# A change to a kernel

A Trainium2 kernel in raw Bass. Each change is traced through the code before it is run; then its result is given, and at the end why.

## The inputs

From the reference program:

~~~python
D_MODEL = 1024
BATCH = 1
SEQ = 256
DEPTH = 2
N_A_LAYERS = DEPTH // 2
N_B_LAYERS = DEPTH - N_A_LAYERS
HG_HEADS = 8
HG_DK = D_MODEL // HG_HEADS
HG_DV = D_MODEL // HG_HEADS
HG_KEY = HG_HEADS * HG_DK
HG_VAL = HG_HEADS * HG_DV
HG_CHUNK = 64
ATT_HEADS = 8
ATT_HD = D_MODEL // ATT_HEADS
ATT_SCALE = ATT_HD ** -0.5
MOBA_BLOCK = 256
MOBA_TOPK = 3
Q_CHUNK = 16
NUM_BUCKETS = 32
MAX_DISTANCE = 1024
N_GROUPS = 4
EXPERTS_PER_GROUP = 8
N_EXPERTS = N_GROUPS * EXPERTS_PER_GROUP
EXPERT_TOPK = 2
EXPERT_FF = D_MODEL // 2
ROW_BLOCK = 128
EPS = 1e-6
kernel_name = 'hgrn2_moba_yoco_hmoe'
_drawn_inputs = setup_inputs
def setup_inputs(seed: int = 0) -> dict:
    key = jax.random.key(seed)
    ks = jax.random.split(key, 24)
    def nrm(k, shape, scale):
        return jax.random.normal(k, shape, jnp.float32) * scale
    res = (2.0 * DEPTH) ** -0.5
    return {
        'x': nrm(ks[0], (BATCH, SEQ, D_MODEL), 1.0),
        'mix_norm': 1.0 + nrm(ks[1], (DEPTH, D_MODEL), 0.05),
        'ffn_norm': 1.0 + nrm(ks[2], (DEPTH, D_MODEL), 0.05),
        'hg_w_in': nrm(ks[3], (N_A_LAYERS, D_MODEL, 2 * HG_KEY + 2 * HG_VAL), D_MODEL ** -0.5),
        'hg_lb': nrm(ks[4], (N_A_LAYERS + 1, HG_KEY), 0.5),
        'hg_o_norm': 1.0 + nrm(ks[5], (N_A_LAYERS, HG_DV), 0.05),
        'hg_w_out': nrm(ks[6], (N_A_LAYERS, HG_VAL, D_MODEL), HG_VAL ** -0.5 * res),
        'kv_norm': 1.0 + nrm(ks[7], (D_MODEL,), 0.05),
        'w_kv': nrm(ks[8], (D_MODEL, 2 * ATT_HEADS * ATT_HD), D_MODEL ** -0.5),
        'k_norm': 1.0 + nrm(ks[9], (ATT_HD,), 0.05),
        'att_w_q': nrm(ks[10], (N_B_LAYERS, D_MODEL, ATT_HEADS * ATT_HD), D_MODEL ** -0.5),
        'q_norm': 1.0 + nrm(ks[11], (N_B_LAYERS, ATT_HD), 0.05),
        'att_w_o': nrm(ks[12], (N_B_LAYERS, ATT_HEADS * ATT_HD, D_MODEL), (ATT_HEADS * ATT_HD) ** -0.5 * res),
        'rel_bias': nrm(ks[13], (NUM_BUCKETS, ATT_HEADS), 0.5),
        'moe_w_group': nrm(ks[14], (DEPTH, D_MODEL, N_GROUPS), D_MODEL ** -0.5),
        'moe_b_group': nrm(ks[15], (DEPTH, N_GROUPS), 0.01),
        'moe_w_expert': nrm(ks[16], (DEPTH, D_MODEL, N_EXPERTS), D_MODEL ** -0.5),
        'moe_b_expert': nrm(ks[17], (DEPTH, N_EXPERTS), 0.01),
        'moe_w_in': nrm(ks[18], (DEPTH, N_EXPERTS, D_MODEL, 2 * EXPERT_FF), D_MODEL ** -0.5),
        'moe_w_out': nrm(ks[19], (DEPTH, N_EXPERTS, EXPERT_FF, D_MODEL), EXPERT_FF ** -0.5 * res),
    }
def setup_inputs(seed=0):
    import zlib
    import numpy as np
    out = dict(_drawn_inputs(seed))
    spreads = {}
    factors = {'kv_norm': 4.582,
     'k_norm': 8.0,
     'q_norm': 5.829,
     'moe_b_group': 6.703,
     'moe_b_expert': 5.332}
    for name, (base, spread) in spreads.items():
        noise = np.random.default_rng([zlib.crc32(name.encode()), seed]).standard_normal(out[name].shape)
        drawn = base * np.exp(spread * noise) if base else spread * noise
        out[name] = __import__('jax').numpy.asarray(drawn.astype(out[name].dtype))
    for name, factor in factors.items():
        out[name] = (out[name] * factor).astype(out[name].dtype)
    return out
~~~

## The kernel

This version passes the check below. Parts that the changes do not touch are left out, as marked.

~~~python
import concourse.bass as bass
from concourse import mybir
from contextlib import ExitStack
FP32 = mybir.dt.float32
I32 = mybir.dt.int32
U8 = mybir.dt.uint8
ALU = mybir.AluOpType
ACT = mybir.ActivationFunctionType
AX = mybir.AxisListType
P = 128
T = 256
TT = T // P
D = 1024
KD = D // P
H = 8
LEVELS = 7
NG, EG = 4, 8
E = NG * EG
FF = 512
KF = FF // P
EPS = 1e-6
QSCALE = float(P) ** -0.5
BLK = 64
CAP = 64
PAIRS = E // 2
RING = 8
UN = 4
ITERS = PAIRS // UN
TURNS = 6 * UN // RING
MIX0, MOE0 = 0, 10
MIX1 = MOE0 + 6 * PAIRS - 2
MOE1 = MIX1 + 8
MOE = [MOE0, MOE1]
NR = 3 * P
XR = 16
(POW_MIX0, _, POW_O, _, POW_FFN0, _, POW_MIX1, _, POW_K, POW_Q, POW_FFN1, _) = range(1, 13)
def build(nc, x, mix_norm, ffn_norm, hg_w_in, hg_lb, hg_o_norm, hg_w_out, kv_norm, w_kv, k_norm,
          att_w_q, q_norm, att_w_o, rel_bias, moe_w_group, moe_b_group, moe_w_expert, moe_b_expert,
          moe_w_in, moe_w_out, c_ident, c_before, c_masks, c_slot, c_prio, c_bucket, c_future, out):
    with ExitStack() as ctx:
        def sb(name, shape, dt=FP32):
            return ctx.enter_context(nc.sbuf_tensor(name, shape, dt))
        def sem(name):
            return ctx.enter_context(nc.semaphore(name))
        ctx.enter_context(nc.allow_non_contiguous_dma(reason="small vectors spread over partitions"))
        ps = ctx.enter_context(nc.psum_tensor("ps", [P, 8, 512], FP32))
        bias_dram = nc.dram_tensor("bias_scratch", (H, P * (NR + 1)), FP32, kind="Internal").ap()
        ring = sb("ring", [P, RING, 4096])
        xs = sb("xs", [P, TT, D])
        ident = sb("ident", [P, P])
        before = sb("before", [P, P])
# ... lines 52 to 61 left out
        br = sb("br", [P, 2, NG + E])
        ms = sb("ms", [P, 18])
        rstd = sb("rstd", [P, 18])
        mhalf = sb("mhalf", [P, 18])
        nmax = sb("nmax", [P, H, 2])
# ... lines 67 to 71 left out
        work = sb("work", [P, 8, 2048])
        def region(i, k=1):
            return work[:, i:i + k, :].rearrange("p r n -> p (r n)")
        hT = region(0).rearrange("p (k t) -> p k t", t=T)
        f_all = region(1)
        ks_all = region(2)
        qp_all = region(3)
        sdiag = region(4).rearrange("p (b t) -> p b t", t=P)
        scross = region(5)[:, 0:1024].rearrange("p (h t) -> p h t", t=P)
        t_odd = region(5)[:, 1024:2048]
        v_all = region(6).rearrange("p (a n) -> p a n", n=D)
        gate = region(7).rearrange("p (a n) -> p a n", n=D)
        xn = region(5).rearrange("p (a n) -> p a n", n=D)
        osq = region(0).rearrange("p (a n) -> p a n", n=D)
        og = region(2).rearrange("p (a n) -> p a n", n=D)
        oT = region(5).rearrange("p (k t) -> p k t", t=T)
        hkvT = hT
        hqT = region(1).rearrange("p (k t) -> p k t", t=T)
        kn = region(2).rearrange("p (a n) -> p a n", n=D)
        qn = region(3).rearrange("p (a n) -> p a n", n=D)
        kT = region(4).rearrange("p (h t) -> p h t", t=T)
        qT = region(5).rearrange("p (h t) -> p h t", t=T)
        bias = region(7).rearrange("p (h s) -> p h s", s=T)
        prob = region(2, 2)[:, 0:H * NR].rearrange("p (h s) -> p h s", s=NR)
        probT = region(0, 2)[:, 0:H * NR].rearrange("p (h s) -> p h s", s=NR)
        hn = region(0).rearrange("p (a n) -> p a n", n=D)
        hrT = region(1).rearrange("p (k t) -> p k t", t=T)
# ... lines 99 to 130 left out
        dv = sem("dve_step")
        ms_ready, rstd_ready = sem("ms_ready"), sem("rstd_ready")
        x_added = sem("residual_added")
        up_part_in, down_part_in = sem("last_up_first_half_in"), sem("last_down_first_half_in")
# ... lines 135 to 138 left out
        f_done, f_exp, k_ready, q_done, q_ready = (sem(n) for n in ("f_done", "f_exp", "k_ready", "q_done", "q_ready"))
        lev_done, upd_ready, pred_done = sem("level_done"), sem("level_operands"), sem("level_scores")
        vg_done, v_ready, g_exp, gate_ready = (sem(n) for n in ("vg_done", "v_ready", "g_exp", "gate_ready"))
        cross_ready = sem("cross_ready")
        o_done, osq_done, og_ready = sem("o_done"), sem("osq_done"), sem("og_ready")
# ... lines 144 to 165 left out
        def chunk(c):
            return ring[:, c % RING, :]
        def in_extra(r, it):
            return is_int(it, 0) and r in (RING, RING + 1)
        def last_pair(it, u):
            return is_int(it, ITERS - 1) and u == UN - 1
        def ring_chunk(layer, r, it):
            return MOE[layer] + r - (0 if is_int(it, 0) and r < RING else 2)
        def gate_or_up(layer, r, it):
            c = extra[r - RING] if in_extra(r, it) else chunk(ring_chunk(layer, r, it))
            return c.rearrange("p (k n) -> p k n", n=512)
        def up_view(c):
            return chunk(c).rearrange("p (k n) -> p k n", n=512)
        def down_view(c):
            return chunk(c).rearrange("p (k n) -> p k n", n=D)
        def over_pairs(eng, body):
            body(0)
            with eng.Fori(1, ITERS - 1) as it:
                body(it)
            body(ITERS - 1)
        def is_int(v, n):
            return type(v) is int and v == n
        block = ctx.enter_context(nc.Block())
        @block.sync
        def _(sp):
# ... lines 191 to 195 left out
            def expert_read(layer, r, it=0):
                q = layer * PAIRS + r // 6
                if r % 6 < 4:
                    return up_done, it * (2 * UN) + (2 * q + 1 + r % 6 // 2)
                return down_done, it * (2 * UN) + (2 * q + 2)
            def read(c):
                if c >= MOE1:
                    return expert_read(1, c - MOE1 + 2)
                if c >= MIX1:
                    return ((kq_done, 2), (kq_done, 4), (kq_done, 6), (kq_done, 8), (av_done, 2), (av_done, 4),
                            (pr_done, 7), (pr_done, 8))[c - MIX1]
                if c >= MOE0:
                    return expert_read(0, c - MOE0 + 2)
                return ((f_done, 2), (f_done, 4), (q_done, 2), (q_done, 4), (vg_done, 2), (vg_done, 4), (vg_done, 6),
                        (vg_done, 8), (pr_done, 3), (pr_done, 4))[c]
            def load(c, dst, src):
                if c >= RING:
                    sp.wait_ge(*read(c - RING))
                sp.dma_start(dst, src).then_inc(loaded[c % RING], 16)
            def load_expert(layer, r, dst, src, it):
                c = ring_chunk(layer, r, it)
                if in_extra(r, it):
                    if layer == 0:
                        sp.wait_ge(o_done, TT)
                        if r == RING:
                            sp.wait_ge(og_ready, 2 * TT)
                    elif r == RING:
                        sp.wait_ge(pv_done, 4)
                        sp.wait_ge(mx_ready, H)
                    else:
                        sp.wait_ge(sc_done, H)
                        sp.wait_ge(pt_done, H)
                    sp.dma_start(dst, src).then_inc(extra_in[r - RING], 16)
                    return
                if is_int(it, 0) and r < RING:
                    sp.wait_ge(*read(c - RING))
# ... lines 232 to 236 left out
            def cols(w, j):
                return w[:, j * 512:(j + 1) * 512].rearrange("(k p) n -> p k n", p=P)
# ... lines 239 to 263 left out
            for j in range(2):
                load(MIX0 + 8 + j, up_view(MIX0 + 8 + j), cols(hg_w_out[0], j))
            def expert_chunk(layer, j, e, copy, c):
                if j < 4:
                    copy(up_view(c), cols(moe_w_in[layer, e], j // 2))
                else:
                    copy(down_view(c), moe_w_out[layer, e].rearrange("(k p) n -> p k n", p=P))
            def experts(layer):
                def load_next(r, it):
                    if in_extra(r, it):
                        load_expert(layer, r, gate_or_up(layer, r, it), cols(moe_w_in[layer, 2 + r % 2], 1), it)
                    else:
                        expert_chunk(layer, r % 6, it * (2 * UN) + (2 * (r // 6) + r % 2),
                                     lambda dst, src: load_expert(layer, r, dst, src, it), ring_chunk(layer, r, it))
                def body(it):
                    order = list(range(6 * UN))
                    if is_int(it, 0):
                        order = order[0:6] + [9, 8] + order[6:8] + order[10:]
                    if is_int(it, ITERS - 1):
                        order = order[:-4]
                    for r in order:
                        load_next(r, it)
                    if is_int(it, ITERS - 1):
                        load_last(it)
# ... lines 288 to 307 left out
            def over(layer):
# ... lines 309 to 311 left out
                with sp.If(n > 1):
                    sp.wait_ge(down_done, 2 * (layer + 1) * PAIRS)
                    with sp.Fori(1, n) as b:
                        with sp.Fori(0, PAIRS) as q:
                            sp.wait_ge(s["x"], b * PAIRS + q - (PAIRS - 1))
                            for j in range(6):
                                expert_chunk(layer, j, q * 2 + j % 2,
                                             lambda dst, src: sp.dma_start(dst, src).then_inc(s["w"], 16), j)
                    sp.wait_ge(s["end"], 1)
            experts(0)
# ... lines 322 to 333 left out
        def _(pool):
            pool.memset(ones[:], 1.0).then_inc(setup, 1)
            pool.memset(mhalf[:], -0.5).then_inc(setup, 1)
            pool.wait_ge(setup, 2)
            def root(i, c0, c1):
                pool.wait_ge(ms_ready, i)
                pool.tensor_tensor(rstd[:, c0:c1], ms[:, c0:c1], mhalf[:, c0:c1], ALU.pow).then_inc(rstd_ready, 1)
            def roots(i, n):
                for a in range(TT):
                    root(i + a, a * n, (a + 1) * n)
            pool.memset(region(4), 0.0).then_inc(setup, 1)
            roots(POW_MIX0, 1)
            pool.wait_ge(rb_ready, 1)
            pool.dma_start(bias_dram.rearrange("h (p n) -> h p n", p=P)[:, :, 0:NR],
                           brow.unsqueeze(1).to_broadcast([H, P, NR])).then_inc(biasout, 16)
            roots(POW_O, H)
            roots(POW_FFN0, 1)
            pool.wait_ge(biasout, 16)
            pool.wait_ge(up_done, 4)
            pool.dma_start(bias, bass.AP(bias_dram.tensor, P - 1, [[NR, P], [P * (NR + 1), H], [1, T]])).then_inc(biasload, 16)
            for a in range(TT):
                root(POW_MIX1 + a, XR + a, XR + a + 1)
            root(POW_K, 0, TT * H)
            root(POW_Q, 0, TT * H)
            roots(POW_FFN1, 1)
        @block.scalar
        def _(act):
            def transposed(n, a, bank, dsts):
                act.wait_ge(nt_done, 2 * n + 2)
                ts = slice(a * P, (a + 1) * P)
                for dst, w in dsts:
                    src = ps[:, bank + 1, :].rearrange("p (k t) -> p k t", t=P)
                    for j in range(4):
                        i = act.activation(dst[:, 4 + j, ts], src[:, j, :], ACT.Copy, scale=wcol[:, w, 4 + j:5 + j])
                    i.then_inc(hT_act, 1)
# ... lines 369 to 376 left out
            for hp in range(4):
                act.wait_ge(q_done, hp + 1)
                act.activation(qp_all[:, hp * 512:(hp + 1) * 512], ps[:, 4 + hp, :], ACT.Copy,
                               scale=QSCALE).then_inc(q_ready, 1)
            act.wait_ge(biasout, 16)
            for i in range(4):
                act.wait_ge(vg_done, i + 1)
                act.activation(gate[:, i % 2, (i // 2) * 512:(i // 2 + 1) * 512], ps[:, 4 + i, :], ACT.Exp,
                               scale=-1.0).then_inc(g_exp, 1)
            for i in range(4):
                act.wait_ge(vg_done, 5 + i)
                act.copy(v_all[:, i % 2, (i // 2) * 512:(i // 2 + 1) * 512], ps[:, 4 + i, :]).then_inc(v_ready, 1)
            act.wait_ge(lev_done, 9)
            act.wait_ge(upd_ready, 8)
            act.copy(scross, ps[:, 0:2, :].rearrange("p b (h t) -> p (b h) t", t=P)).then_inc(cross_ready, 1)
            for a in range(TT):
                act.wait_ge(o_done, a + 1)
                act.activation(osq[:, a, :], ps[:, 4 + 2 * a:6 + 2 * a, :].rearrange("p b n -> p (b n)"),
                               ACT.Square).then_inc(osq_done, 1)
            def oT_tile(n, a, dst):
                for b in range(2):
                    act.wait_ge(ot_done, 2 * n + b + 1)
                    act.copy(dst[:, 4 * b:4 * b + 4, a * P:(a + 1) * P],
                             ps[:, 2 * a + b, :].rearrange("p (k t) -> p k t", t=P)).then_inc(oT_ready, 1)
            for a in range(TT):
                oT_tile(a, a, oT)
            def weighted_columns(layer, buf, half, bank):
                for k in range(4):
                    i = act.activation(xgT[:, buf, 4 * half + k, :], ps[:, bank, k * P:(k + 1) * P], ACT.Copy,
                                       scale=wcol[:, 3 + layer, 4 * half + k:4 * half + k + 1])
                return i
            def over(layer):
# ... lines 409 to 411 left out
                with act.If(n > 1):
                    with act.Fori(1, n) as b:
                        with act.Fori(0, PAIRS) as q:
# ... lines 415 to 417 left out
                            weighted_columns(layer, 0, 1, 5)
                            act.copy(spread, ps[:, 0, 0:T]).then_inc(s["xg"], 1)
                            act.wait_ge(s["up"], v)
                            act.activation(en, ps[:, 6, :], ACT.Exp, scale=-1.0).then_inc(s["exp"], 1)
                            act.wait_ge(s["y"], v)
                            act.copy(y, ps[:, 6:8, :].rearrange("p b n -> p (b n)")).then_inc(s["ye"], 1)
                    act.wait_ge(s["end"], 1)
            def moe(layer):
# ... lines 426 to 432 left out
                def gathered(it, u, half):
                    q = P0 + u
                    act.wait_ge(gat_done, it * (2 * UN) + (2 * q + half + 1))
                    if not (type(it) is int and it * UN + q < 2):
                        act.wait_ge(up_done, it * (2 * UN) + 2 * (q - 1))
                    bank = 7 if is_int(it, 0) and u == 0 and half else 4
                    weighted_columns(layer, u % 2, half, bank).then_inc(xg_ready, 1)
                def body(it):
                    for u in range(UN):
# ... lines 442 to 450 left out
                        for half in range(2):
                            act.wait_ge(down_done, it * (2 * UN) + (2 * q + 1 + half))
                            if not (type(it) is int and it * UN + q < 1):
                                act.wait_ge(c_done, it * (2 * UN) + 2 * q)
                            act.copy(y[:, half * 512:(half + 1) * 512], ps[:, 6 + half, :]).then_inc(y_ready, 1)
                gathered(0, 0, 0)
                gathered(0, 0, 1)
# ... lines 458 to 462 left out
            for i in range(8):
# ... lines 464 to 466 left out
                if i < TT:
                    act.wait_ge(rstd_ready, POW_MIX1 + a)
                act.activation(dst[:, a, half * 512:(half + 1) * 512], ps[:, (i // 4) * 4 + 2 * a + half, :],
                               ACT.Square, scale=rstd[:, XR + a:XR + a + 1]).then_inc(sq_done, 1)
            def heads_T(i0, dst, w):
                for b in range(4):
                    act.wait_ge(tkq_done, i0 + b + 1)
                    act.activation(dst[:, 2 * b:2 * b + 2, :], ps[:, i0 + b, :].rearrange("p (k t) -> p k t", t=T),
                                   ACT.Copy, scale=kqcol[:, w:w + 1]).then_inc(kqT_ready, 1)
            def att_v(i):
                act.wait_ge(av_done, i + 1)
                act.activation(v_all[:, i % 2, (i // 2) * 512:(i // 2 + 1) * 512], ps[:, i, :], ACT.Copy,
                               scale=rstd[:, XR + i % 2:XR + i % 2 + 1]).then_inc(av_ready, 1)
            def head_exp(h):
                act.wait_ge(mx_ready, h + 1)
                act.activation(prob[:, h, 0:P], prob[:, h, 0:P], ACT.Exp, bias=nmax[:, h, 0:1],
                               accum_out=esum[:, h, 0:1])
                act.activation(prob[:, h, P:NR], prob[:, h, P:NR], ACT.Exp, bias=nmax[:, h, 1:2],
                               accum_out=esum[:, h, 1:2]).then_inc(ex_done, 1)
            def prob_T(h):
                act.wait_ge(pt_done, h + 1)
                act.copy(probT[:, h, :], ps[:, 4 + h % 4, 0:NR]).then_inc(pT_ready, 1)
            def heads_o(b):
                act.wait_ge(pv_done, b + 1)
                act.copy(oT[:, 2 * b:2 * b + 2, :], ps[:, b, :].rearrange("p (k t) -> p k t", t=T))\
                   .then_inc(oT_ready, 1)
            heads_T(0, kT, 0)
# ... lines 494 to 505 left out
            prob_T(6)
            prob_T(7)
            for b in range(1, 4):
                heads_o(b)
            moe(1)
        @block.vector
        def _(dve):
            steps = [0]
            def link(ins):
                steps[0] += 1
                ins.then_inc(dv, 1)
                dve.wait_ge(dv, steps[0])
            def rms(i, c0, c1, width, meanwhile=lambda: None):
                dve.tensor_scalar(ms[:, c0:c1], ms[:, c0:c1], 1.0 / width, EPS, ALU.mult, ALU.add)\
                   .then_inc(ms_ready, 1)
                meanwhile()
                dve.wait_ge(rstd_ready, i)
            def transposed(n, a, bank, dsts):
                dve.wait_ge(nt_done, 2 * n + 1)
                ts = slice(a * P, (a + 1) * P)
                for dst, w in dsts:
                    src = ps[:, bank, :].rearrange("p (k t) -> p k t", t=P)
                    dve.tensor_tensor(dst[:, 0:4, ts], src, wcol[:, w, 0:4].unsqueeze(2).to_broadcast([P, 4, P]),
                                      ALU.mult).then_inc(hT_dve, 1)
            def norm(i, dst, a, meanwhile=lambda: None):
                link(dve.tensor_tensor_reduce(out=dst[:, a, :], in0=xs[:, a, :], in1=xs[:, a, :], scale=1.0,
                                              scalar=0.0, op0=ALU.mult, op1=ALU.add, accum_out=ms[:, a:a + 1]))
                rms(i + a, a, a + 1, D, meanwhile)
                dve.tensor_scalar(dst[:, a, :], xs[:, a, :], rstd[:, a:a + 1], None, ALU.mult).then_inc(xn_ready, 1)
            def add_projection(n, a, half):
                dve.wait_ge(pr_done, 4 * n + 2 * a + half + 1)
                dst = xs[:, a, half * 512:(half + 1) * 512]
                dve.tensor_tensor(dst, dst, ps[:, 4 + 2 * a + half, :], ALU.add).then_inc(x_added, 1)
                dve.wait_ge(x_added, 4 * n + 2 * a + half + 1)
            def projected_and_normed(n, i):
                add_projection(n, 0, 0)
                add_projection(n, 0, 1)
                norm(i, hn, 0)
                transposed((2, 6)[n], 0, 0, [(hrT, 3 + n)])
                add_projection(n, 1, 0)
                add_projection(n, 1, 1)
                norm(i, hn, 1, lambda: transposed((2, 6)[n] + 1, 1, 2, [(hrT, 3 + n)]))
            for a in range(TT):
                dve.wait_ge(x_in, 16 * TT)
                norm(POW_MIX0, xn, a)
            dve.wait_ge(w_in, SMALL)
            link(dve.tensor_tensor(lbw[:, 4, :], lbl[:, 0, :], lbl[:, 1, :], ALU.max))
# ... lines 553 to 575 left out
            def level(l):
                dve.wait_ge(lev_done, l + 1)
                m = 1 << l >> 1
                if l == 0:
                    dve.tensor_tensor(qp_all, qp_all, f_all, ALU.mult).then_inc(upd_ready, 1)
                else:
                    t_now, t_next = (f_all, t_odd) if l % 2 else (t_odd, f_all)
# ... lines 583 to 588 left out
                    dve.tensor_tensor(kv[:, :, 0, :], kv[:, :, 0, :],
                                      tv[:, :, 1].unsqueeze(2).to_broadcast([P, nb, m]), ALU.mult)\
                       .then_inc(upd_ready, 1)
                    if l < LEVELS:
                        link(dve.tensor_tensor(t_next[:, 0:nb], tv[:, :, 0], tv[:, :, 1], ALU.mult))
                dve.copy_predicated(sdiag, masks[:, l:l + 1, :].to_broadcast([P, 2 * H, P]),
                                    ps[:, 0:4, :].rearrange("p b (h t) -> p (b h) t", t=P)).then_inc(pred_done, 1)
                dve.wait_ge(upd_ready, l + 1)
                dve.wait_ge(pred_done, l + 1)
            def silu_gate(i):
                gv = gate[:, i % 2, (i // 2) * 512:(i // 2 + 1) * 512]
                dve.wait_ge(g_exp, i + 1)
                link(dve.tensor_scalar(gv, gv, 1.0, None, ALU.add))
                link(dve.reciprocal(gv, gv))
                link(dve.tensor_tensor(gv, ps[:, 4 + i, :], gv, ALU.mult))
                g3 = gv.rearrange("p (h n) -> p h n", n=P)
                dve.tensor_tensor(g3, g3, onorm[:, :].unsqueeze(1).to_broadcast([P, 4, P]), ALU.mult)\
                   .then_inc(gate_ready, 1)
            dve.wait_ge(masks_ld, 16)
            link(dve.tensor_copy(masks[:], masks_in))
            dve.wait_ge(late_in, LATE)
            link(dve.tensor_scalar(kqcol[:, 2:3], kqcol[:, 1:2], QSCALE, None, ALU.mult))
            dve.wait_ge(setup, 3)
            dve.wait_ge(q_ready, 4)
            dve.wait_ge(k_ready, 4)
            for l in range(LEVELS + 1):
                level(l)
                if l < 4:
                    silu_gate(l)
            dve.wait_ge(gate_ready, 4)
            for a in range(TT):
                dve.wait_ge(osq_done, a + 1)
                link(dve.tensor_reduce(ms[:, a * H:(a + 1) * H], osq[:, a, :].rearrange("p (h n) -> p h n", n=P),
                                       AX.X, ALU.add))
                rms(POW_O + a, a * H, (a + 1) * H, P)
                for h in range(H):
                    i = dve.scalar_tensor_tensor(og[:, a, h * P:(h + 1) * P],
                                                 ps[:, 4 + 2 * a + h // 4, (h % 4) * P:(h % 4 + 1) * P],
                                                 rstd[:, a * H + h:a * H + h + 1], gate[:, a, h * P:(h + 1) * P],
                                                 ALU.mult, ALU.mult)
                    if h % 4 == 3:
                        i.then_inc(og_ready, 1)
            projected_and_normed(0, POW_FFN0)
            def router(layer):
                dve.wait_ge(rt_done, layer + 1)
                for a in range(TT):
                    i = dve.scalar_tensor_tensor(lg[:, a, :], ps[:, 4, a * (NG + E):(a + 1) * (NG + E)],
                                                 rstd[:, a:a + 1], br[:, layer, :], ALU.mult, ALU.add)
                link(i)
                def b(v, n):
                    return v.unsqueeze(2).to_broadcast([P, TT, n])
                def one_hot(dst, tmp, v, mx, n):
                    link(dve.tensor_reduce(mx, v, AX.X, ALU.max))
                    link(dve.tensor_tensor(tmp, v, b(mx, n), ALU.is_equal))
                    link(dve.tensor_tensor(tmp, tmp, prio[:, 0:n].unsqueeze(1).to_broadcast([P, TT, n]), ALU.mult))
                    link(dve.tensor_reduce(ss, tmp, AX.X, ALU.max))
                    link(dve.tensor_tensor(dst, tmp, b(ss, n), ALU.is_equal))
                one_hot(goh, gpr, lg[:, :, 0:NG], gmx, NG)
                dve.tensor_tensor(gpr, lg[:, :, 0:NG], b(gmx, NG), ALU.subtract).then_inc(gl_ready, 1)
                link(dve.tensor_tensor(tmp32, lg[:, :, NG:].rearrange("p a (g e) -> p a g e", g=NG),
                                       goh.unsqueeze(3).to_broadcast([P, TT, NG, EG]), ALU.mult))
                link(dve.tensor_reduce(es, tmp32.rearrange("p a g e -> p a e g"), AX.X, ALU.add))
                one_hot(oh1, pr8, es, m1, EG)
                link(dve.scalar_tensor_tensor(es2, oh1, -3e38, es, ALU.mult, ALU.add))
                one_hot(oh2, pr8, es2, m2, EG)
                dve.tensor_tensor(dd, m2, m1, ALU.subtract).then_inc(el_ready, 1)
                link(dve.tensor_tensor(a8, oh1, oh2, ALU.add))
                dve.tensor_tensor(asg.rearrange("p a (g e) -> p a g e", g=NG), goh.unsqueeze(3)
                                  .to_broadcast([P, TT, NG, EG]), a8.unsqueeze(2).to_broadcast([P, TT, NG, EG]),
                                  ALU.mult).then_inc(asg_ready, 1)
                dve.wait_ge(gl_exp, layer + 1)
                link(dve.tensor_reduce(gsm, gex, AX.X, ALU.add))
                dve.wait_ge(el_exp, layer + 1)
                link(dve.tensor_scalar(w1, e2, 1.0, None, ALU.add))
                link(dve.tensor_tensor(w1, w1, gsm, ALU.mult))
                link(dve.reciprocal(w1, w1))
                link(dve.tensor_tensor(w2, w1, e2, ALU.mult))
                link(dve.tensor_tensor(oh1, oh1, b(w1, EG), ALU.mult))
                link(dve.tensor_tensor(oh2, oh2, b(w2, EG), ALU.mult))
                link(dve.tensor_tensor(wt8, oh1, oh2, ALU.add))
                link(dve.tensor_tensor(tmp32, goh.unsqueeze(3).to_broadcast([P, TT, NG, EG]),
                                       wt8.unsqueeze(2).to_broadcast([P, TT, NG, EG]), ALU.mult))
                t3 = tmp32.rearrange("p a g e -> p a (g e)")
                for a in range(TT):
                    i = dve.tensor_copy(wgt[:, :, a, :], t3[:, a, :].rearrange("p (q e) -> p q e", e=2))
                dve.wait_ge(pos_done, layer + 1)
                link(dve.scalar_tensor_tensor(tpos, ps[:, 5, 0:TT * E].rearrange("p (a e) -> p a e", e=E), 1.0, asg,
                                              ALU.add, ALU.mult))
                for a in range(TT):
                    i = dve.tensor_scalar(pos[:, :, a, :], tpos[:, a, :].rearrange("p (q e) -> p q e", e=2), -1.0,
                                          None, ALU.add)
                link(i)
            def passes(layer):
                dve.wait_ge(count_done, layer + 1)
                link(dve.tensor_reduce(cmx, ps[:, 6, 0:E], AX.X, ALU.max))
                for j in range(1, 4):
                    i = dve.tensor_scalar(nblf[:, j:j + 1], cmx, float(j * CAP), None, ALU.is_gt)
                link(i)
                link(dve.tensor_reduce(nblf[:, 0:1], nblf[:, 1:4], AX.X, ALU.add))
                dve.tensor_scalar(nblk[:, layer:layer + 1], nblf[:, 0:1], 1.0, None, ALU.add).then_inc(nblk_ready, 1)
# ... lines 689 to 722 left out
            def build_pick(q, signal):
                ins = dve.tensor_tensor(pick, pos[:, q].unsqueeze(3).to_broadcast([P, TT, 2, BLK]),
                                        slot[:, :].unsqueeze(1).unsqueeze(1).to_broadcast([P, TT, 2, BLK]),
                                        ALU.is_equal)
                ins.then_inc(signal, 1)
# ... lines 728 to 747 left out
                def spread_out(it, u):
                    q = P0 + u
                    dve.wait_ge(st_done, it * UN + (q + 1))
                    if not (type(it) is int and it * UN + q < 1):
                        dve.wait_ge(c_done, it * (2 * UN) + 2 * q)
                    dve.tensor_copy(spread, ps[:, 5, 0:T]).then_inc(s_ready, 1)
                def pick_for(it, u):
                    q = P0 + u
                    if not (type(it) is int and it * UN + q < 1):
                        dve.wait_ge(gat_done, it * (2 * UN) + 2 * q)
                        dve.wait_ge(pickw_ready, it * UN + q)
                    build_pick(it * UN + u, pick_ready)
                def weigh(it, u):
                    q = P0 + u
                    dve.wait_ge(pick_ready, it * UN + (q + 1))
                    if not (type(it) is int and it * UN + q < 1):
                        dve.wait_ge(st_done, it * UN + q)
                    dve.tensor_tensor(pickw, pick, wgt[:, it * UN + u].unsqueeze(3).to_broadcast([P, TT, 2, BLK]),
                                      ALU.mult).then_inc(pickw_ready, 1)
                pick_for(0, 0)
                passes(layer)
                def body(it):
                    for u in range(UN):
                        last = last_pair(it, u)
                        weigh(it, u)
                        if not last:
                            pick_for(it, u + 1)
                        silu(it, u)
                        spread_out(it, u)
# ... lines 777 to 833 left out
        def _(pe):
            def mm(o, l, r, start=True, stop=True):
                return pe.matmul(o, l, r, start=start, stop=stop)
            def tr(o, i):
                return pe.transpose(o, i, ident[:])
            def arrived(c, it=0):
                pe.wait_ge(loaded[c % RING], it * (16 * TURNS) + 16 * (c // RING + 1))
            def transposes(n, a, bank, src):
                for k in range(KD):
                    i = tr(ps[:, bank + k // 4, (k % 4) * P:(k % 4 + 1) * P], src[:, a, k * P:(k + 1) * P])
                    if k % 4 == 3:
                        i.then_inc(nt_done, 1)
            def hT_ready(n):
                pe.wait_ge(hT_dve, n)
                pe.wait_ge(hT_act, n)
            def project(c, lhs, bank, a, signal):
                arrived(c)
                for k in range(KD):
                    i = mm(ps[:, bank, :], lhs[:, k, a * P:(a + 1) * P], up_view(c)[:, k, :], k == 0, k == KD - 1)
                i.then_inc(signal, 1)
            pe.wait_ge(c_in, 16)
# ... lines 855 to 858 left out
            for j, (signal, bank0) in enumerate(((f_done, 0), (q_done, 4))):
                for hp in range(4):
# ... lines 861 to 867 left out
                    for h in (2 * hp, 2 * hp + 1):
                        for k in range(KD):
                            i = mm(ps[:, bank0 + hp, (h % 2) * T:(h % 2 + 1) * T],
                                   up_view(c)[:, k, (h % 4) * P:(h % 4 + 1) * P], hT[:, k, :], k == 0, k == KD - 1)
                    i.then_inc(signal, 1)
                if j == 0:
                    pe.wait_ge(rb_in, 16 * 3)
                    mm(ps[0:H, 7, 0:NR], rbw, bucket).then_inc(rb_done, 1)
            q3 = qp_all.rearrange("p (h t) -> p h t", t=T)
            k3 = ks_all.rearrange("p (h t) -> p h t", t=T)
            pe.wait_ge(k_ready, 4)
            pe.wait_ge(q_ready, 4)
            for l in range(LEVELS + 1):
                if l:
                    pe.wait_ge(upd_ready, l)
                    pe.wait_ge(pred_done, l)
                for h in range(H):
                    for a in range(TT):
                        b = 2 * h + a
                        i = mm(ps[:, b // 4, (b % 4) * P:(b % 4 + 1) * P], k3[:, h, a * P:(a + 1) * P],
                               q3[:, h, a * P:(a + 1) * P])
                i.then_inc(lev_done, 1)
                if l >= 4:
                    pe.wait_ge(gate_ready, l - 3)
                project(MIX0 + 4 + l // 2, hT, 4 + l % 4, l % 2, vg_done)
            pe.wait_ge(upd_ready, LEVELS + 1)
            pe.wait_ge(pred_done, LEVELS + 1)
            for h in range(H):
                i = mm(ps[:, h // 4, (h % 4) * P:(h % 4 + 1) * P], k3[:, h, 0:P], q3[:, h, P:T])
            i.then_inc(lev_done, 1)
            pe.wait_ge(v_ready, 4)
            for a in range(TT):
                if a:
                    pe.wait_ge(cross_ready, 1)
                for h in range(H):
                    o = ps[:, 4 + 2 * a + h // 4, (h % 4) * P:(h % 4 + 1) * P]
                    if a:
                        mm(o, scross[:, h, :], v_all[:, 0, h * P:(h + 1) * P], True, False)
                    i = mm(o, sdiag[:, 2 * h + a, :], v_all[:, a, h * P:(h + 1) * P], a == 0, True)
                i.then_inc(o_done, 1)
            def out_and_router(layer, n, c, lhs):
                for i in range(4):
                    a, half = i // 2, i % 2
                    if layer == 0 and half == 0:
                        if a:
                            pe.wait_ge(oT_ready, 2)
                        for k in range(KD):
                            if k % 4 == 0:
                                pe.wait_ge(og_ready, 2 * a + k // 4 + 1)
                            j = tr(ps[:, 2 * a + k // 4, (k % 4) * P:(k % 4 + 1) * P], og[:, a, k * P:(k + 1) * P])
                            if k % 4 == 3:
                                j.then_inc(ot_done, 1)
                        pe.wait_ge(oT_ready, 2 * a + 2)
                    project(c + half, lhs, 4 + i, a, pr_done)
                    if i == 2:
                        pe.wait_ge(x_added, 4 * layer + 2)
                        transposes(n, 0, 0, xs)
                router(layer, 0)
                pe.wait_ge(x_added, 4 * layer + 4)
                transposes(n + 1, 1, 2, xs)
                router(layer, 1)
            def router(layer, a):
                for k in range(KD):
                    if k == 0:
                        pe.wait_ge(hT_dve, (3, 9)[layer] + a)
                    if k == KD // 2:
                        pe.wait_ge(hT_act, (3, 9)[layer] + a)
                    i = mm(ps[:, 4, a * (NG + E):(a + 1) * (NG + E)], hrT[:, k, a * P:(a + 1) * P],
                           wr[:, layer, k, :], k == 0, k == KD - 1)
                if a == TT - 1:
                    i.then_inc(rt_done, 1)
            out_and_router(0, 2, MIX0 + 8, oT)
            def gather(q, bank, half, signal):
                for k in range(4):
                    for a in range(TT):
                        i = mm(ps[:, bank, k * P:(k + 1) * P], hn[:, a, (4 * half + k) * P:(4 * half + k + 1) * P],
                               pick[:, a].rearrange("p e s -> p (e s)"), a == 0, a == TT - 1)
                if signal is not None:
                    i.then_inc(signal, 1)
                return i
            def up(weights, bank, buf, signal, ks=range(KD)):
                for k in ks:
                    for x2 in range(2):
                        rows = slice(x2 * BLK, (x2 + 1) * BLK)
                        i = mm(ps[rows, bank, :], xgT[:, buf, k, rows], weights[x2][:, k, :], k == 0, k == KD - 1)
                if signal is not None:
                    i.then_inc(signal, 1)
            def hidden_T(bank, signal):
                for k in range(KF):
                    i = tr(ps[:, bank, k * P:(k + 1) * P], hid[:, k * P:(k + 1) * P])
                i.then_inc(signal, 1)
            def down(c, half, signal):
                for k in range(KF):
                    for x2 in range(2):
                        rows = slice(x2 * BLK, (x2 + 1) * BLK)
                        i = mm(ps[rows, 6 + half, :], hidT[:, k, rows],
                               down_view(c + x2)[:, k, half * 512:(half + 1) * 512], k == 0, k == KF - 1)
                if signal is not None:
                    i.then_inc(signal, 1)
            def spread_T(bank, signal):
                for a in range(TT):
                    i = tr(ps[:, bank, a * P:(a + 1) * P], pickw[:, a].rearrange("p e s -> p (e s)"))
                if signal is not None:
                    i.then_inc(signal, 1)
# ... lines 972 to 999 left out
            def moe(layer):
                pe.wait_ge(asg_ready, layer + 1)
                mm(ps[:, 5, 0:E], before[:], asg[:, 0, :])
                mm(ps[:, 5, E:2 * E], ones[:], asg[:, 0, :], True, False)
                mm(ps[:, 5, E:2 * E], before[:], asg[:, 1, :], False, True).then_inc(pos_done, 1)
                mm(ps[:, 6, 0:E], ones[:], asg[:, 0, :], True, False)
                mm(ps[:, 6, 0:E], ones[:], asg[:, 1, :], False, True).then_inc(count_done, 1)
                P0 = layer * PAIRS
                def gather_next(it, u, half):
                    q = P0 + u
                    if half == 0:
                        pe.wait_ge(pick_ready, it * UN + (q + 1))
                    if not (type(it) is int and it * UN + q < 1 and half == 0):
                        pe.wait_ge(xg_ready, it * (2 * UN) + (2 * q + half))
                    gather(None, 4, half, gat_done)
# ... lines 1015 to 1094 left out
            def heads_transposes(src, bank0, n0):
                for a in range(TT):
                    pe.wait_ge(kqn_ready, n0 + a + 1)
                    if a == 0:
                        pe.wait_ge(kqn_ready, n0 + 2)
                    for h in range(H):
                        i = tr(ps[:, bank0 + h // 2, (h % 2) * T + a * P:(h % 2) * T + (a + 1) * P],
                               src[:, a, h * P:(h + 1) * P])
                        if a and h % 2:
                            i.then_inc(tkq_done, 1)
            def att_v(i):
                pe.wait_ge(kqT_ready, i + 1)
                project(MIX1 + 4 + i // 2, hkvT, i, i % 2, av_done)
            def scores(h):
                if h >= 4:
                    pe.wait_ge(mx_ready, h - 3)
                bank = 4 + h % 4
                mm(ps[:, bank, 0:P], qT[:, h, 0:P], kT[:, h, 0:P])
                mm(ps[:, bank, P:NR], qT[:, h, P:T], kT[:, h, :]).then_inc(sc_done, 1)
            def probs_T(h):
                pe.wait_ge(pn_ready, h + 1)
                if h < 4:
                    pe.wait_ge(mx_ready, h + 5)
                else:
                    pe.wait_ge(pT_ready, h - 3)
                for j in range(3):
                    i = tr(ps[:, 4 + h % 4, j * P:(j + 1) * P], prob[:, h, j * P:(j + 1) * P])
                i.then_inc(pt_done, 1)
            def probs_v(b):
                pe.wait_ge(pT_ready, 2 * b + 2)
                for h in (2 * b, 2 * b + 1):
                    o = (h % 2) * T
                    mm(ps[:, b, o:o + T], v_all[:, 0, h * P:(h + 1) * P], probT[:, h, 0:T], True, False)
                    i = mm(ps[:, b, o + P:o + T], v_all[:, 1, h * P:(h + 1) * P], probT[:, h, T:NR], False, True)
                i.then_inc(pv_done, 1)
# ... lines 1130 to 1151 left out
SMALL = 16 * 2
LATE = 16 * 18
_INS = ['x', 'mix_norm', 'ffn_norm', 'hg_w_in', 'hg_lb', 'hg_o_norm', 'hg_w_out', 'kv_norm', 'w_kv', 'k_norm',
# ... lines 1155 to 1181 left out
def kernel(**inputs):
# ... lines 1183 to 1187 left out
    def give(name, a):
        arrays[name] = a
        args.append(nc.dram_tensor(name, a.shape, mybir.dt.from_np(a.dtype), kind="ExternalInput").ap())
# ... lines 1191 to 1194 left out
    args.append(nc.dram_tensor("out_0", (1, T, D), FP32, kind="ExternalOutput").ap())
# ... lines 1196 to 1199 left out
~~~

## The check

Each version is built for the chip and then run in the instruction-level simulator with its race detector on. The run must end, and the outputs must be finite and agree with the reference within bounds. A version can fail by a data race, a semaphore race, a deadlock, NaN or inf, wrong values, a read of memory that it has not written, or a refusal by the build. The simulator fills memory that was never written with NaN and refuses most reads of bytes that still belong to an earlier tile.

## Change 1, to the kernel above

~~~diff
--- before.py
+++ after.py
@@ -33,7 +33,7 @@
 MOE = [MOE0, MOE1]
 NR = 3 * P
 XR = 16
-(POW_MIX0, _, POW_O, _, POW_FFN0, _, POW_MIX1, _, POW_K, POW_Q, POW_FFN1, _) = range(1, 13)
+(POW_MIX0, _, POW_O, _, _, _, POW_FFN0, _, POW_MIX1, _, POW_K, POW_Q, POW_FFN1, _) = range(1, 15)
 def build(nc, x, mix_norm, ffn_norm, hg_w_in, hg_lb, hg_o_norm, hg_w_out, kv_norm, w_kv, k_norm,
           att_w_q, q_norm, att_w_o, rel_bias, moe_w_group, moe_b_group, moe_w_expert, moe_b_expert,
           moe_w_in, moe_w_out, c_ident, c_before, c_masks, c_slot, c_prio, c_bucket, c_future, out):
@@ -216,7 +216,7 @@
                 c = ring_chunk(layer, r, it)
                 if in_extra(r, it):
                     if layer == 0:
-                        sp.wait_ge(o_done, TT)
+                        sp.wait_ge(o_done, 4)
                         if r == RING:
                             sp.wait_ge(og_ready, 2 * TT)
                     elif r == RING:
@@ -346,7 +346,8 @@
             pool.wait_ge(rb_ready, 1)
             pool.dma_start(bias_dram.rearrange("h (p n) -> h p n", p=P)[:, :, 0:NR],
                            brow.unsqueeze(1).to_broadcast([H, P, NR])).then_inc(biasout, 16)
-            roots(POW_O, H)
+            for g in range(4):
+                root(POW_O + g, 4 * g, 4 * g + 4)
             roots(POW_FFN0, 1)
             pool.wait_ge(biasout, 16)
             pool.wait_ge(up_done, 4)
@@ -386,12 +387,13 @@
             for i in range(4):
                 act.wait_ge(vg_done, 5 + i)
                 act.copy(v_all[:, i % 2, (i // 2) * 512:(i // 2 + 1) * 512], ps[:, 4 + i, :]).then_inc(v_ready, 1)
-            act.wait_ge(lev_done, 9)
-            act.wait_ge(upd_ready, 8)
-            act.copy(scross, ps[:, 0:2, :].rearrange("p b (h t) -> p (b h) t", t=P)).then_inc(cross_ready, 1)
-            for a in range(TT):
-                act.wait_ge(o_done, a + 1)
-                act.activation(osq[:, a, :], ps[:, 4 + 2 * a:6 + 2 * a, :].rearrange("p b n -> p (b n)"),
+            for g in range(4):
+                if g == 2:
+                    act.wait_ge(lev_done, 9)
+                    act.wait_ge(upd_ready, 8)
+                    act.copy(scross, ps[:, 0:2, :].rearrange("p b (h t) -> p (b h) t", t=P)).then_inc(cross_ready, 1)
+                act.wait_ge(o_done, g + 1)
+                act.activation(osq[:, g // 2, (g % 2) * 512:(g % 2 + 1) * 512], ps[:, 4 + g, :],
                                ACT.Square).then_inc(osq_done, 1)
             def oT_tile(n, a, dst):
                 for b in range(2):
@@ -515,9 +517,11 @@
                 steps[0] += 1
                 ins.then_inc(dv, 1)
                 dve.wait_ge(dv, steps[0])
-            def rms(i, c0, c1, width, meanwhile=lambda: None):
+            def mean_ready(c0, c1, width):
                 dve.tensor_scalar(ms[:, c0:c1], ms[:, c0:c1], 1.0 / width, EPS, ALU.mult, ALU.add)\
                    .then_inc(ms_ready, 1)
+            def rms(i, c0, c1, width, meanwhile=lambda: None):
+                mean_ready(c0, c1, width)
                 meanwhile()
                 dve.wait_ge(rstd_ready, i)
             def transposed(n, a, bank, dsts):
@@ -616,18 +620,22 @@
                 if l < 4:
                     silu_gate(l)
             dve.wait_ge(gate_ready, 4)
-            for a in range(TT):
-                dve.wait_ge(osq_done, a + 1)
-                link(dve.tensor_reduce(ms[:, a * H:(a + 1) * H], osq[:, a, :].rearrange("p (h n) -> p h n", n=P),
-                                       AX.X, ALU.add))
-                rms(POW_O + a, a * H, (a + 1) * H, P)
-                for h in range(H):
-                    i = dve.scalar_tensor_tensor(og[:, a, h * P:(h + 1) * P],
-                                                 ps[:, 4 + 2 * a + h // 4, (h % 4) * P:(h % 4 + 1) * P],
-                                                 rstd[:, a * H + h:a * H + h + 1], gate[:, a, h * P:(h + 1) * P],
-                                                 ALU.mult, ALU.mult)
-                    if h % 4 == 3:
-                        i.then_inc(og_ready, 1)
+            def o_squares(g):
+                dve.wait_ge(osq_done, g + 1)
+                link(dve.tensor_reduce(ms[:, 4 * g:4 * g + 4], osq[:, g // 2, (g % 2) * 512:(g % 2 + 1) * 512]
+                                       .rearrange("p (h n) -> p h n", n=P), AX.X, ALU.add))
+                mean_ready(4 * g, 4 * g + 4, P)
+            for a in range(TT):
+                o_squares(2 * a)
+                o_squares(2 * a + 1)
+                for g in (2 * a, 2 * a + 1):
+                    dve.wait_ge(rstd_ready, POW_O + g)
+                    for j in range(4):
+                        h = 4 * (g % 2) + j
+                        i = dve.scalar_tensor_tensor(og[:, a, h * P:(h + 1) * P], ps[:, 4 + g, j * P:(j + 1) * P],
+                                                     rstd[:, 4 * g + j:4 * g + j + 1], gate[:, a, h * P:(h + 1) * P],
+                                                     ALU.mult, ALU.mult)
+                    i.then_inc(og_ready, 1)
             projected_and_normed(0, POW_FFN0)
             def router(layer):
                 dve.wait_ge(rt_done, layer + 1)
@@ -892,19 +900,20 @@
                 project(MIX0 + 4 + l // 2, hT, 4 + l % 4, l % 2, vg_done)
             pe.wait_ge(upd_ready, LEVELS + 1)
             pe.wait_ge(pred_done, LEVELS + 1)
-            for h in range(H):
-                i = mm(ps[:, h // 4, (h % 4) * P:(h % 4 + 1) * P], k3[:, h, 0:P], q3[:, h, P:T])
-            i.then_inc(lev_done, 1)
             pe.wait_ge(v_ready, 4)
             for a in range(TT):
                 if a:
+                    for h in range(H):
+                        i = mm(ps[:, h // 4, (h % 4) * P:(h % 4 + 1) * P], k3[:, h, 0:P], q3[:, h, P:T])
+                    i.then_inc(lev_done, 1)
                     pe.wait_ge(cross_ready, 1)
                 for h in range(H):
                     o = ps[:, 4 + 2 * a + h // 4, (h % 4) * P:(h % 4 + 1) * P]
                     if a:
                         mm(o, scross[:, h, :], v_all[:, 0, h * P:(h + 1) * P], True, False)
                     i = mm(o, sdiag[:, 2 * h + a, :], v_all[:, a, h * P:(h + 1) * P], a == 0, True)
-                i.then_inc(o_done, 1)
+                    if h % 4 == 3:
+                        i.then_inc(o_done, 1)
             def out_and_router(layer, n, c, lhs):
                 for i in range(4):
                     a, half = i // 2, i % 2
~~~

### Trace

1. Hunks in order.
 - Constants: six names of the power counter shift; the range becomes 1 to 14.
 - SP `load_expert`: layer 0 waits `o_done` 4 in place of 2.
 - Pool: four `root` calls of four columns replace two of eight.
 - ACT: the `scross` copy moves behind two squares. Squares become four of 512 columns, one per PSUM bank 4 to 7, each incrementing `osq_done`.
 - DVE: `rms` is split into `mean_ready` plus the wait.
 - DVE: `o_squares(g)` on `ms[:, 4g:4g+4]`, then `og` writes per group with `og_ready`.
 - PE: the eight cross matmuls (banks 0, 1) move after the `a == 0` output matmuls and after `v_ready`; `o_done` is incremented at h = 3 and h = 7.

2. Constants. The left side has 14 names for 14 values: POW_MIX0 = 1, POW_O = 3 (3 to 6), POW_FFN0 = 7, POW_MIX1 = 9, POW_K = 11, POW_Q = 12, POW_FFN1 = 13. `ms_ready` gets 2 increments from MIX0, then 4 from the groups, so FFN0's first is the seventh. The numbering agrees.

3. SP. `o_done` is now incremented at a=0, h=3 (1), h=7 (2), a=1, h=3 (3), h=7 (4). The old value 2 meant both tiles; 4 means both tiles now. The cross matmuls precede increment 3 on PE, and the Trainium skill's tensor engine page says matmuls start and complete in program order, so 4 covers them too. The definition of `extra` is left out, but the condition stands for the same PE work as before.

4. Pool. Do two roots in flight collide? Group 0 uses columns 0:4 of `ms` and `rstd`, group 1 uses 4:8. No bytes are shared. `root(POW_O + g, ...)` waits `ms_ready` 3, 4, 5, 6, which `mean_ready` supplies once per group. DVE's reduce into `ms[:, 4:8]` can run while Pool reads `ms[:, 0:4]`; again disjoint. FFN0's later write of `ms[:, 0:1]` follows DVE's wait for `rstd_ready` 3 to 6, so Pool has finished its reads.

5. ACT and PE, possible cycle. PE: o_done 1, 2, then the cross matmuls, `lev_done` 9, then waits `cross_ready` 1. ACT: g=0 needs `o_done` 1, g=1 needs `o_done` 2, then at g=2 it waits `lev_done` 9 and `upd_ready` 8, copies `scross`, signals `cross_ready`, then waits `o_done` 3. Each wait has its increment earlier on the other engine, save `upd_ready` 8, which DVE increments and PE has waited for too. No deadlock here.

6. PSUM banks. While ACT squares bank 4 (g=0), PE writes bank 5 for h=4..7. While ACT or DVE reads banks 4 and 5, PE writes banks 0 and 1 (cross), later 6 and 7. DVE reads bank 4+g only after `osq_done` g+1 at least, so ACT has left it. Banks 0 and 1 were last read by DVE's level 7, closed by `pe.wait_ge(pred_done, LEVELS + 1)`. ACT's `scross` copy follows `lev_done` 9 and precedes PE's next use of those banks through `cross_ready`. Banks are clean.

7. SBUF bytes that the moved matmuls read. `mm(ps[:, h // 4, ...], k3[:, h, 0:P], q3[:, h, P:T])` reads `k3 = ks_all.rearrange(...)` with `ks_all = region(2)`, and `q3` over `qp_all = region(3)`. Head h of `k3[:, h, 0:P]` is columns 256h to 256h+127 of region 2. Who writes region 2 next? `og = region(2).rearrange("p (a n) -> p a n", n=D)`: `og[:, 0, :]` is columns 0 to 1023 of the same region, and `og[:, 1, :]` is columns 1024 to 2047.

8. Is the DVE write of `og[:, 0, ...]` still behind the cross matmuls? In the old order the cross matmuls preceded the first `o_done`, and `osq_done` 1 required `o_done` 1, so every `og` write followed them. In the new order, by hand for a=0:
 - PE: 8 matmuls of a=0, `o_done` 1 at h=3 and 2 at h=7, then cross h=0 to 7, then `lev_done` 9.
 - ACT: g=0 waits `o_done` 1, squares, `osq_done` 1; g=1 waits `o_done` 2, squares, `osq_done` 2. The wait for `lev_done` 9 stands only at g=2.
 - DVE: `o_squares(0)` waits `osq_done` 1, `o_squares(1)` waits `osq_done` 2; then `dve.wait_ge(rstd_ready, POW_O + 0)`, that is 3.
 - Pool: root 3 waits `ms_ready` 3, incremented by DVE.
 - DVE then writes `og[:, 0, 0:128]`, columns 0 to 127 of region 2.

9. Could some other wait carry the order? DVE's waits before this write include `upd_ready` 8 and `pred_done` 8 (its own increments), `lev_done` up to 8 in `level(7)`, `gate_ready` 4, `osq_done` 2 and `rstd_ready` 3. Pool's earlier waits in the visible code concern `rb_ready`, `setup` and `ms_ready`. None depends on `lev_done` 9, `cross_ready` or `o_done` 3. The highest PE point reached is `o_done` 2, before the first cross matmul. So cross h=0, reading columns 0 to 127, and the `og` write of h=0 into the same columns are unordered. The same holds for h=1 (columns 256 to 383) against `og` head 2, h=2 against head 4, and h=3 (768 to 895) against head 6. The first write comes in group g=0.

10. Remaining a=1 side. `o_squares(2)` waits `osq_done` 3, which requires `o_done` 3, so `og[:, 1, ...]` falls after the cross matmuls; heads 4 to 7 of `k3` are safe. `scross` (region 5) against `oT` (region 5): ACT's `oT` copy follows `ot_done`, issued by PE after all a=1 matmuls. `osq` (region 0) over `hT`: `o_done` 1 follows the last `project` that reads `hT`. `hn` over `osq` comes after DVE's own linked reduces. These hold.

11. Weighing. The PE read of `ks_all` against the DVE write of `og[:, 0, :]` has no edge on any schedule, although ACT, DVE and Pool latencies may often let the matmuls finish first. A detector that follows semaphore order should report it whatever the timing. Values might even come out right, so wrong numbers rank behind it. No deadlock, count or operand fault was found. The forecast is a data race in SBUF region 2, between the moved cross matmuls and the first group of `og` writes.

Verdict before the run: it fails with a data race (chance of passing: 4 in 100).

### Result

The version failed with a data race.

~~~text
RaceCondition: Single-core race (core 0)
WRITE(work) without proper synchronization with prior op READ(work) which is PE instruction #346, but this WRITE is only synchronized with PE instructions through #345.
Prior Instruction I-3590 :  PE Matmult out=[dt.float32@ps_set:[[4096, 128], [1, 128]]] in=[dt.float32@work_set+6272:[[16384, 128], [1, 128]], dt.float32@work_set+4096:[[16384, 128], [1, 128]]] start_tensor_calc=True stop_tensor_calc=True tile_size=(128, 128) tile_position=(0, 0) 
Current Instruction I-1949 : DVE TensorScalarPtr wait:S[rstd_ready]>=3 out=[dt.float32@work_set+4096:[[16384, 128], [1, 128]]] in=[dt.float32@ps_set+2048:[[4096, 128], [1, 128]], dt.float32@rstd_set:[[18, 128], [1, 1]], dt.float32@work_set+14336:[[16384, 128], [1, 128]]] op0=AluOpType.mult reverse0=False op1=AluOpType.mult reverse1=False apply_transpose=False is_tensor_scalar_addr=False is_scalar_tensor_tensor=True is_tensor_tensor_scan=False negate_second_output=False 
~~~

## Trying a fix

Steps 8 and 9 found it: PE #346 is cross matmul h=0, reading `work+4096`, and I-1949 writes `og` there behind only #345 and `rstd_ready` 3. DVE needs `lev_done` 9 before its first `og` write; waiting there leaves the early squares and roots unhindered.

~~~diff
--- before.py
+++ after.py
@@ -629,4 +629,5 @@
                 o_squares(2 * a)
                 o_squares(2 * a + 1)
+                dve.wait_ge(lev_done, 9)
                 for g in (2 * a, 2 * a + 1):
                     dve.wait_ge(rstd_ready, POW_O + g)
~~~

The ninth `lev_done` increment sits on the last cross matmul, so all eight reads of `ks_all` end before any `og` write. No cycle arises: PE reaches that increment after `v_ready` 4 and earlier DVE signals only. At a=1 the wait already holds, and no count moves. The remaining risk is a second fault hidden by the first, for instance in the left-out lines for `extra`; `o_done` 4 still covers all PE reads there. Chance of passing: 93 in 100.

The patched version passed the check.

The run confirms that this wait closes the reported race with the simulator raising nothing else; the patched version was not run on a chip. It cures the fault and keeps the four groups, the early squares and both roots ahead of the signal. Given up is only the overlap of the first two groups' `og` writes with the cross matmuls. Holding ACT's second square for `lev_done` 9 would also order them, but that square would then stand behind the cross matmuls. The try's "`v_ready` 4 and earlier DVE signals only" is too narrow: PE also passes waits on loaded chunks and on `q_ready` from ACT before that increment. None of these follows an `og` write, so there is still no cycle.

## Why change 1 failed

The rule, from the code and the message: a buffer's overwrite must be ordered, by a wait or a chain of waits, after the completion of every earlier read of those bytes on another engine. In the kernel before the change the cross matmuls preceded the first `o_done`, so every `og` write stood behind them through `osq_done`; no wait on DVE named them. The Trainium skill's architecture page calls unsynchronised concurrent access to the same memory a real hazard, so a chip has it too. Whether DVE would overtake in practice is not run.

The trace in hindsight. Steps 7 to 9 decided it: they found the shared region, traced DVE's waits back to `o_done` 2 and placed the cross matmuls after it.

Step 1 is false in "six names of the power counter shift": five named constants change value (`POW_FFN0`, `POW_MIX1`, `POW_K`, `POW_Q`, `POW_FFN1`), while `POW_MIX0` and `POW_O` keep 1 and 3. Step 2's values recount correctly.

The patched version keeps the new group order, so its pass agrees with steps 4 to 6 for the simulator. Step 3 left `extra` open because its definition is left out.

To carry over. When matmuls are moved past the signal that released their operands' buffer, list every buffer they read and check that each later overwrite of those bytes, under any view name of the same region, is ordered after the moved matmuls, either by its own wait or through a chain of waits that starts at a signal from the new position or later.
